# A change to a kernel

A Trainium2 kernel in raw Bass. Each change is traced through the code before it is run; then its result is given, and at the end why.

## The inputs

From the reference program:

~~~python
D_MODEL = 1024
BATCH = 1
SEQ = 512
DEPTH = 1
MEM_LEN = 256
ATTN_HEADS = 16
ATTN_KV_HEADS = 4
HEAD_DIM = 64
WINDOW = 128
BLOCK = 128
SSD_EXPAND = 2
D_INNER = SSD_EXPAND * D_MODEL
SSD_HEAD_DIM = 64
SSD_HEADS = D_INNER // SSD_HEAD_DIM
SSD_GROUPS = 8
D_STATE = 128
CONV_K = 5
CHUNK = 128
X_HEADS = 4
X_HEAD_DIM = 128
D_FF = 4 * D_MODEL
EPS = 1e-6
Q_W = ATTN_HEADS * HEAD_DIM
KV_W = ATTN_KV_HEADS * HEAD_DIM
BC_W = SSD_GROUPS * D_STATE
XBC_W = D_INNER + 2 * BC_W
DT_W = 2 * SSD_HEADS
GATE_W = 2 * D_MODEL
OFF_K = Q_W
OFF_V = OFF_K + KV_W
OFF_Z = OFF_V + KV_W
OFF_XBC = OFF_Z + D_INNER
OFF_DT = OFF_XBC + XBC_W
OFF_GATE = OFF_DT + DT_W
D_IN_PROJ = OFF_GATE + GATE_W
CHUNK_2 = 64
ROPE_THETA = 10000.0
A_HEADS = 8
A_DK = 64
A_DV = 64
CONV_K_2 = 4
B_HEADS = 8
B_KV_HEADS = 2
B_HD = 64
IDX_HEADS = 8
IDX_HD = 64
TOPK_MAX = 256
N_GROUPS = 4
EXPERTS_PER_GROUP = 4
N_EXPERTS = N_GROUPS * EXPERTS_PER_GROUP
TOPK_IN_GROUP = 2
D_EXPERT = 256
A_QK_W = A_HEADS * A_DK
def setup_inputs(seed=0):
    out = dict(first_inputs(seed))
    for name, value in second_inputs(seed + 1).items():
        if name != "x":
            out[name + "_2"] = value
    return out
def setup_inputs(seed=0):
    import zlib
    import numpy as np
    out = dict(_drawn_inputs(seed))
    spreads = {}
    factors = {'attn_sink': 7.432,
     'conv_b': 2.708,
     'd_skip': 3.666,
     'norm_cross': 5.583,
     'norm_mem': 5.48,
     'b_gate_2': 5.098,
     'a_norm_g_2': 3.445,
     'b_router_group_2': 27.217,
     'b_router_expert_2': 12.046,
     'final_norm_g_2': 8.0,
     'norm_ffn': 3.907,
     'norm2_g_2': 3.138}
    for name, (base, spread) in spreads.items():
        noise = np.random.default_rng([zlib.crc32(name.encode()), seed]).standard_normal(out[name].shape)
        drawn = base * np.exp(spread * noise) if base else spread * noise
        out[name] = jnp.asarray(drawn.astype(out[name].dtype))
    for name, factor in factors.items():
        out[name] = (out[name] * factor).astype(out[name].dtype)
    return out
~~~

## The kernel

This version passes the check below. Parts that the changes do not touch are left out, as marked.

~~~python
from contextlib import ExitStack
import numpy as np
import concourse.bass as bass
from concourse import mybir
ALU = mybir.AluOpType
ACT = mybir.ActivationFunctionType
F32 = mybir.dt.float32
I32 = mybir.dt.int32
F32R = mybir.dt.float32r
AX = mybir.AxisListType
P = 128
T = 512
NT = T // P
D = 1024
DC = D // P
BANK = 512
EPS = 1e-6
WIDE = 256
NEG = -1e30
MEM = 256
HEADS, KV_HEADS, HD = 16, 4, 64
D_INNER, SSD_HEADS, GROUPS, D_STATE, TAPS = 2048, 32, 8, 128, 5
GH = SSD_HEADS // GROUPS
GW = D_INNER // GROUPS
X_HEADS, XD = 4, 128
D_FF = 4096
OFF_K = HEADS * HD
OFF_V = OFF_K + KV_HEADS * HD
OFF_Z = OFF_V + KV_HEADS * HD
OFF_XBC = OFF_Z + D_INNER
OFF_DT = OFF_XBC + D_INNER + 2 * GROUPS * D_STATE
OFF_GATE = OFF_DT + 2 * SSD_HEADS
AH, AD, TAPS_2 = 8, 64, 4
BH, BKV = 8, 2
# ... lines 35 to 47 left out
    def __init__(self, tensor):
        self.hi, self.lo = tensor[:, 0], tensor[:, 1]
    def shaped(self, chunks, n):
        part = Pair.__new__(Pair)
        part.hi, part.lo = (t.rearrange("p a b -> p (a b)")[:, 0:chunks * n].rearrange("p (a b) -> p a b", a=chunks)
                            for t in (self.hi, self.lo))
        return part
class Core:
    def __init__(self, nc, ctx):
        self.nc, self.ctx = nc, ctx
        self.ps = ctx.enter_context(nc.psum_tensor("ps", [P, 8, BANK], F32))
        self.ring = ctx.enter_context(nc.sbuf_tensor("ring", [P, 2, 4096], F32))
# ... lines 60 to 62 left out
        self.top = 0
        self.pairs = 0
        self.landed = [self.semaphore(f"raw_weights_landed_{s}") for s in range(Project.RAW)]
        self.raw_count = [0] * Project.RAW
        self.hi_made = self.semaphore("weights_hi_made")
        self.split = self.semaphore("weights_split")
        self.pair_hi = self.semaphore("activation_hi_made")
        self.pair_made = self.semaphore("activation_split")
        self.unit_ready = self.semaphore("product_ready")
        self.unit_stored = {e: self.semaphore(f"product_stored_{e}") for e in ("act", "dve")}
        self.followed = self.semaphore("product_followed")
        self.slots = self.units = self.chunks = self.follows = 0
        self.stored = {"act": 0, "dve": 0}
        self.fence = {e: self.semaphore(f"stage_done_{e}") for e in ("pe", "act", "dve", "pool")}
    def semaphore(self, name):
        return self.ctx.enter_context(self.nc.semaphore(name))
    def take_pair(self, chunks, n):
        size = 2 * chunks * n
        self.top = -(-self.top // 8) * 8
        assert self.top + size <= self.arena_size, (self.top, size)
        t = self.nc.alloc_sbuf_tensor_at(f"pair_{self.pairs}", [P, 2, chunks, n], F32R,
                                         offset=self.arena_at + 4 * self.top)
# ... lines 85 to 90 stand in the diff
        v = self.arena[:, self.top:self.top + n]
        self.top += n
        if len(shape) == 2:
            v = v.rearrange("p (a b) -> p a b", a=shape[0])
        elif len(shape) == 3:
            v = v.rearrange("p (a b c) -> p a b c", a=shape[0], b=shape[1])
        elif len(shape) == 4:
            v = v.rearrange("p (a b c d) -> p a b c d", a=shape[0], b=shape[1], c=shape[2])
        return v
    def finish(self, eng, name):
        eng.drain().then_inc(self.fence[name], 1)
    def begin(self, eng, stage):
        if stage:
            for other in self.fence.values():
                eng.wait_ge(other, stage)
def product(nc, out, lhs, rhs, start, stop):
    nc.tensor.matmul(out, lhs[1], rhs[0], start=start, stop=False)
    nc.tensor.matmul(out, lhs[0], rhs[1], start=False, stop=False)
# ... lines 109 to 127 stand in the diff
        chunks = follows = 0
        self.slot0, self.unit0, self.stored0 = core.slots, core.units, dict(core.stored)
        if start:
            core.chunks += start[2]
        self.chunk0, self.follow0, self.landed0 = core.chunks, core.follows, list(core.raw_count)
        for j in jobs:
            for i in range(j.slots):
                first = len(self.units)
                step = dict(j=j, i=i, first=first, needs=dict(count) if j.needs and i == 0 else None,
# ... lines 137 to 145 left out
        self.count, self.chunks, self.follows = count, chunks, follows
# ... lines 147 to 152 left out
        core.chunks += repeat * chunks
        core.follows += repeat * follows
# ... lines 155 to 160 stand in the diff
        with eng.Fori(0, self.repeat) as r:
# ... lines 162 to 166 left out
    def sync(self, sp):
        core = self.core
        if self.slot0:
            sp.wait_ge(core.split, self.slot0)
        if self.repeat == 1:
# ... lines 172 to 178 stand in the diff
            self.rounds(sp, lambda r: [self.load(sp, k, r) for k in range(self.n)])
# ... lines 180 to 192 left out
    def split_hi(self, act, k, r):
        core, n = self.core, self.width(k)
        par = k % self.RAW
        act.wait_ge(core.landed[par], self.landed0[par] + 16 * (k // self.RAW + 1) + 16 // self.RAW * self.n * r)
        act.activation(self.pair.hi[:, k % 2, 0:n], self.raw(k)[:, 0:n], ACT.Copy).then_inc(core.hi_made, 1)
    def split_lo(self, dve, k, r):
        core, n = self.core, self.width(k)
# ... lines 200 to 228 left out
    def source_lo(self, dve, k, r):
        if k < self.n and self.plan[k]["source"]:
            step = self.plan[k]
# ... lines 232 to 236 left out
    def multiply(self, pe, k, r):
        core, nc = self.core, self.core.nc
        step = self.plan[k]
        j, first = step["j"], step["first"]
        pe.wait_ge(core.split, self.slot0 + k + 1 + r * self.n)
        self.wait_needs(pe, step, r)
        w = [t[:, k % 2, 0:j.kc * j.cols].rearrange("p (k n) -> p k n", k=j.kc) for t in (self.pair.hi, self.pair.lo)]
        a = (j.act.hi, j.act.lo)
        for u in range(j.per_slot):
            m = first + u
            bank = m % self.BANKS
            if m >= self.BANKS or self.repeat > 1:
# ... lines 249 to 252 left out
                pe.wait_ge(core.unit_stored[e], self.stored0[e] + c + r * self.count[e])
                if f > 0:
                    pe.wait_ge(core.followed, self.follow0 + f + r * self.follows)
                else:
                    assert not self.units[m - self.BANKS][2] or m < self.BANKS and self.repeat == 1
# ... lines 258 to 263 stand in the diff
                    mm = product(nc, core.ps[0:width, bank, 0:j.nt], [x[:, c, u * P:u * P + width] for x in w],
                                 [x[:, c, 0:j.nt] for x in a], **flags)
# ... lines 266 to 277 stand in the diff
                    e, c, _ = self.units[m - j.per_slot]
                    eng.wait_ge(core.unit_stored[e], self.stored0[e] + c + r * self.count[e])
                j.store(eng, i, u, core.ps[:, m % self.BANKS, :], r).then_inc(core.unit_stored[name], 1)
            elif j.follow:
                eng.wait_ge(core.unit_stored["act"], self.stored0["act"] + self.units[m][1] + r * self.count["act"])
                j.follow(eng, i, u, r).then_inc(core.followed, 1)
        if k + 2 < self.n or self.repeat > 1:
            if name == "act":
                eng.wait_ge(core.unit_ready, self.unit0 + first + j.per_slot + r * len(self.units))
# ... lines 287 to 289 left out
        if k + 1 < self.n and self.plan[k + 1]["source"]:
            if name == "act":
                eng.wait_ge(core.unit_ready, self.unit0 + first + j.per_slot + r * len(self.units))
# ... lines 293 to 295 left out
    def scalar(self, act):
        self.split_hi(act, 0, 0)
        assert not (self.plan[0]["source"] and self.repeat > 1)
        self.start_hi(act)
# ... lines 300 to 305 stand in the diff
        self.start_lo(dve)
# ... lines 307 to 316 stand in the diff
def columns_of(w, kc, width, base=0, row0=0):
    view = w.rearrange("(k p) n -> p k n", p=P)
    return lambda i, r: view[:, row0:row0 + kc, base + i * width:base + (i + 1) * width]
def feature_norm(core, stage, src, gain, dst, nt=T):
    nc, ps = core.nc, core.ps
    mark = core.top
    sq = core.take(DC, nt)
    v, r, a = core.take(nt), core.take(nt), core.take(nt)
    core.top = mark
    squares, summed, var_ready, root_ready = core.norm_sems
    k = core.norms
    core.norms += 1
    def scalar(act):
        for c in range(DC):
            act.activation(sq[:, c, :], src[:, c, :], ACT.Square).then_inc(squares, 1)
        act.wait_ge(var_ready, k + 1)
        act.activation(r, v, ACT.Sqrt).then_inc(root_ready, 1)
    def tensor(pe):
        for c in range(DC):
            pe.wait_ge(squares, DC * k + c + 1)
            mm = nc.tensor.matmul(ps[:, 4, 0:nt], core.ones, sq[:, c, :], start=c == 0, stop=c == DC - 1)
        mm.then_inc(summed, 1)
    def vector(dve):
        dve.wait_ge(summed, k + 1)
        dve.tensor_scalar(v, ps[:, 4, 0:nt], 1.0 / D, EPS, ALU.mult, ALU.add).then_inc(var_ready, 1)
        dve.wait_ge(root_ready, k + 1)
        newton_rsqrt(core, dve, v, r, a)
        for c in range(DC):
# ... lines 345 to 350 stand in the diff
    dve.tensor_tensor(a, r, r, ALU.mult)
    dve.drain()
    dve.tensor_tensor(a, a, v, ALU.mult)
    dve.drain()
    dve.tensor_scalar(a, a, -0.5, 1.5, ALU.mult, ALU.add)
    dve.drain()
    dve.tensor_tensor(r, r, a, ALU.mult)
    dve.drain()
def mixer_kernel(nc, IN, out, debug):
    with ExitStack() as ctx:
        core = Core(nc, ctx)
        ps = core.ps
# ... lines 363 to 368 stand in the diff
        PROWS = 3
        rows = core.take(PROWS, P)
        cols = core.take(PROWS * P)
        col = {}
        pieces, at = [], 0
        for name, n in (("norm_mix", 8), ("norm_cross", 8), ("norm_mem", 8), ("norm_ffn", 8), ("norm_final", 8),
# ... lines 375 to 381 left out
            done = 0
            while done < n:
                m = min(n - done, P - at % P)
                pieces.append((rows[at % P:at % P + m, at // P, :], flat[done:done + m, :]))
                done, at = done + m, at + m
        assert at <= PROWS * P
        x_at = core.top
        xT = core.take(DC, T)
        hT = core.take(DC, T)
# ... lines 391 to 398 left out
        def stage_load():
            mark = core.top
# ... lines 401 to 419 left out
            def vector(dve):
                dve.memset(rows, 0.0).then_inc(s_prow, 1)
                for c in range(DC // 2):
                    dve.wait_ge(s_turned, c + 1)
                    dve.tensor_copy(xT[:, c, :], ps[:, c, :]).then_inc(s_copied, 1)
                dve.wait_ge(s_turned, DC + 1)
                dve.tensor_copy(cols, ps[:, 0, 0:PROWS * P]).then_inc(s_made, 1)
            def scalar(act):
                for c in range(DC // 2, DC):
                    act.wait_ge(s_turned, c + 1)
                    act.activation(xT[:, c, :], ps[:, c, :], ACT.Copy)
            def tensor(pe):
# ... lines 432 to 437 left out
                pe.wait_ge(s_small, 16 * len(pieces))
# ... lines 439 to 443 left out
        s_turned_to = sem("activations_turned")
        turns = [0]
        def turn(src, dst, chunks, nt=T):
            base = turns[0]
            turns[0] += chunks
            def tensor(pe):
                for c in range(chunks):
                    for t in range(nt // P):
                        mm = nc.tensor.transpose(ps[:, c, t * P:(t + 1) * P], src[:, t, c * P:(c + 1) * P], core.ident)
                    mm.then_inc(s_turned_to, 1)
            def vector(dve):
                for c in range(chunks):
# ... lines 456 to 474 stand in the diff
            return lambda eng, i, u, acc, r: eng.tensor_tensor(dst[:, i * per_slot + u, :], acc,
                                                               dst[:, i * per_slot + u, :], ALU.add)
        def gate_store(dst, bias=None):
            def store(eng, i, u, acc, r):
                m = i * 2 + u
                return eng.activation(dst[:, m, :], acc, ACT.Sigmoid, bias=0.0 if bias is None else bias[:, m:m + 1])
            return store
        def times_store(dst, gate, per_slot=2):
# ... lines 483 to 486 left out
        def add_times_store(dst, gate, scratch, per_slot=2, wait=None):
            def store(eng, i, u, acc, r):
                m = i * per_slot + u
                if wait:
                    eng.wait_ge(*wait)
                eng.tensor_tensor(scratch[:, u % 2, :], acc, gate[:, m, :], ALU.mult)
                eng.drain()
                return eng.tensor_tensor(dst[:, m, :], dst[:, m, :], scratch[:, u % 2, :], ALU.add)
            return store
        def broadcast(src, n):
# ... lines 497 to 503 stand in the diff
            v = core.take(NT, KV_HEADS * HD)
            W = 3 * P
            dist = core.take(W)
            dist2 = core.take(W)
            sink = core.take(HEADS)
            above = core.top
            attn = core.take(NT, D)
# ... lines 511 to 516 stand in the diff
                for half in range(2):
                    for copy in range(2):
                        ins = eng.activation(kd[64 * copy:64 * copy + 64, 2 * u + half, :],
                                             acc[64 * half:64 * half + 64, :], ACT.Copy)
                return ins
# ... lines 522 to 536 stand in the diff
             out_stored) = mix_sems
            first_sp = first["sp"]
            def sync(sp):
                sp.dma_start(sink, broadcast(IN["attn_sink"], HEADS)).then_inc(s_sink, 16)
                first_sp(sp)
            first["sp"] = sync
            def pool(gp):
# ... lines 544 to 549 left out
                gp.affine_select(out=dist2, in_=dist2, compare_op=ALU.is_ge, fill=1e32, base=2 * P,
                                 pattern=[[-1, W]], channel_multiplier=1)
# ... lines 552 to 643 stand in the diff
                dve.tensor_scalar(a, x, -1.0, None, ALU.mult)
# ... lines 645 to 666 left out
            def scalar(act):
                act.wait_ge(r0, base + 1)
                act.activation(u, u, ACT.Exp).then_inc(r1, 1)
            return vector, scalar
        ssdT = None
        def stages_ssd():
            mark = core.top
# ... lines 674 to 676 left out
            H = SSD_HEADS
# ... lines 678 to 681 left out
            whole = core.take(2, NT, H)
            bias, alog = core.take(2, H), core.take(2, H)
# ... lines 684 to 689 left out
            s_par, sp0, sp1, s_a, s_exp, s_a_ready, s_sums = (
# ... lines 691 to 701 stand in the diff
            def sync(sp):
                core.begin(sp, before)
# ... lines 704 to 711 stand in the diff
                for c in range(NT):
# ... lines 713 to 722 left out
                                                       in1=alog[:, d, :], op0=ALU.mult, op1=ALU.mult)
# ... lines 724 to 732 stand in the diff
                soft_a(act)
                act.wait_ge(s_sums, 1)
                flat = lambda t: t.rearrange("p d c h -> p (d c h)")
# ... lines 736 to 744 stand in the diff
                for bank, masks in ((0, (LE, GE)), (1, (core.ones, core.ones)), (2, (GT, LT))):
# ... lines 746 to 1119 left out
            def ssd_pool(gp):
                with gp.Fori(0, GROUPS) as g:
                    def steps(n):
# ... lines 1123 to 1145 left out
                    ins.then_inc(diag_done, 1)
# ... lines 1147 to 1175 stand in the diff
            memT = core.take(DC, MEM)
# ... lines 1177 to 1180 left out
            pr, pt = core.take(3, MEM), core.take(2, MEM)
            U = X_HEADS * NT
            shift, total, den = (core.take(U) for _ in range(3))
            above = core.top
            mt = core.take(MT, D)
            s_mem, normed = sem("memory_landed"), sem("cross_probs_normed")
            (scores_ready, scores_read, shift_ready, probs_ready, probs_turned, turned_copied, out_ready,
             out_stored) = mix_sems
            U0 = HEADS * NT
            before = len(stages)
# ... lines 1191 to 1284 left out
        ROUNDS = 4
# ... lines 1286 to 1359 left out
            def scalar(act):
                act.wait_ge(pads, 1)
                first_act(act)
            first["act"] = scalar
            first_dve = first["dve"]
            def vector(dve):
                dve.memset(up[:, :, 0:PAD], 0.0).then_inc(pads, 1)
                first_dve(dve)
# ... lines 1368 to 1877 left out
            def vector(dve):
                first_dve(dve)
                angle_vector(dve)
# ... lines 1881 to 2074 left out
        def stages_moe():
# ... lines 2076 to 2247 left out
            yield Project(core, weights, [j for e in range(PER) for j in expert(e)] +
                               [down(IN["w_exp_down_2"][0].rearrange("e f n -> (e f) n"), expT)],
                               repeat=ROUNDS, start=(hP, hT, DC)).programs()
        def stages_store():
            mark = core.top
# ... lines 2253 to 2256 left out
            def tensor(pe):
                for c in range(DC):
                    for t in range(NT):
                        mm = nc.tensor.transpose(ps[:, c, t * P:(t + 1) * P], hT[:, c, t * P:(t + 1) * P], core.ident)
                    mm.then_inc(f_turned, 1)
            def vector(dve):
                for c in range(0, DC, 2):
                    dve.wait_ge(f_turned, c + 1)
                    dve.tensor_copy(final[:, :, c * P:(c + 1) * P], ps[:, c, :].rearrange("p (t n) -> p t n", t=NT))
            def scalar(act):
                for c in range(1, DC, 2):
                    act.wait_ge(f_turned, c + 1)
                    act.activation(final[:, :, c * P:(c + 1) * P], ps[:, c, :].rearrange("p (t n) -> p t n", t=NT),
                                   ACT.Copy)
            yield dict(pe=tensor, dve=vector, act=scalar)
            before = len(stages)
# ... lines 2273 to 2277 left out
            yield dict(sp=sync)
# ... lines 2279 to 2299 stand in the diff
        for st in stages_ssd():
            run(st)
        core.top = mark2 = core.top - DC * T
# ... lines 2303 to 2312 left out
        core.top = mark2
        for st in stages_moe():
            run(st)
        core.top = mark2
# ... lines 2317 to 2359 left out
    arrays, IN = {}, {}
# ... lines 2361 to 2363 left out
        IN[name] = nc.dram_tensor(f"in_{name}", a.shape, mybir.dt.from_np(a.dtype), kind="ExternalInput").ap()
# ... lines 2365 to 2372 left out
~~~

## The check

Each version is built for the chip and then run in the instruction-level simulator with its race detector on. The run must end, and the outputs must be finite and agree with the reference within bounds. A version can fail by a data race, a semaphore race, a deadlock, NaN or inf, wrong values, a read of memory that it has not written, or a refusal by the build. The simulator fills memory that was never written with NaN and refuses most reads of bytes that still belong to an earlier tile.

## Change 1, to the kernel above

~~~diff
--- before.py
+++ after.py
@@ -85,6 +85,11 @@
         self.pairs += 1
         self.top += size
         return Pair(t)
+    def pair_at(self, at, chunks, n):
+        top, self.top = self.top, at
+        pair = self.take_pair(chunks, n)
+        self.top = top
+        return pair
     def take(self, *shape):
         n = int(np.prod(shape))
         assert self.top + n <= self.arena_size, (self.top, n)
@@ -109,19 +114,28 @@
     return nc.tensor.matmul(out, lhs[0], rhs[0], start=False, stop=stop)
 class Job:
     def __init__(self, kind, weights, act, kc, cols, slots, store, on="act", nt=T, needs=False, source=None,
-                 follow=None, with_last=False):
+                 follow=None, with_last=False, fresh=None):
         self.kind, self.weights, self.act, self.kc, self.cols = kind, weights, act, kc, cols
         self.slots, self.store, self.on, self.nt, self.needs = slots, store, on, nt, needs
-        self.source, self.follow, self.with_last = source, follow, with_last
+        self.source, self.follow, self.with_last, self.fresh = source, follow, with_last, fresh
         self.per_slot = -(-cols // P) if kind == "features" else nt // P
         assert kc * cols <= Project.SLOT
         assert not follow or on == "act"
+class Beside:
+    def __init__(self, steps, **engines):
+        self.steps, self.engines = steps, engines
+        self.done = dict.fromkeys(engines, 0)
+    def upto(self, name, eng, n):
+        while name in self.engines and self.done[name] < min(n, self.steps):
+            self.engines[name](eng, self.done[name])
+            self.done[name] += 1
 class Project:
     BANKS = 4
     SLOT = 2048
     RAW = 4
-    def __init__(self, core, weights, jobs, repeat=1, start=None, params=None):
+    def __init__(self, core, weights, jobs, repeat=1, start=None, params=None, lead=None, beside=None, between_loads=None):
         self.core, self.repeat, self.pair, self.start = core, repeat, weights, start
+        self.lead, self.beside, self.between_loads = lead or {}, beside, between_loads
         self.plan, self.units = [], []
         self.params = params
         count = {"act": 0, "dve": 0}
@@ -155,6 +169,15 @@
         for e in count:
             core.stored[e] += repeat * count[e]
         assert repeat == 1 or (self.n % self.RAW == 0 and len(self.units) % self.BANKS == 0)
+        assert not beside or repeat == 1
+        self.pieces = sum(p["j"].per_slot * p["j"].kc for p in self.plan)
+    def steps_by(self, pieces):
+        return -(-self.beside.steps * pieces // self.pieces)
+    def aside(self, name, eng, pieces):
+        if self.beside:
+            self.beside.upto(name, eng, self.steps_by(pieces))
+    def pieces_before(self, k, u):
+        return sum(p["j"].per_slot * p["j"].kc for p in self.plan[:k]) + u * self.plan[k]["j"].kc
     def rounds(self, eng, body):
         if self.repeat == 1:
             return body(0)
@@ -172,7 +195,11 @@
             for k in range(self.n):
                 if k == self.RAW and self.params:
                     self.params(sp)
+                if self.between_loads:
+                    self.between_loads(sp, k)
                 self.load(sp, k, 0)
+            if self.between_loads:
+                self.between_loads(sp, self.n)
             if self.n <= self.RAW and self.params:
                 self.params(sp)
         else:
@@ -258,6 +285,8 @@
             for c in range(j.kc):
                 if step["source"] and u == 0:
                     pe.wait_ge(core.pair_made, self.chunk0 + step["chunks"] + c + 1 + r * self.chunks)
+                if j.fresh is not None and step["i"] == 0 and u == 0:
+                    pe.wait_ge(core.pair_made, j.fresh + c + 1)
                 flags = dict(start=c == 0, stop=c == j.kc - 1)
                 if j.kind == "features":
                     width = min(P, j.cols - u * P)
@@ -266,12 +295,15 @@
                 else:
                     mm = product(nc, core.ps[:, bank, 0:j.cols], [x[:, c, u * P:(u + 1) * P] for x in a],
                                  [x[:, c, :] for x in w], **flags)
-            mm.then_inc(core.unit_ready, 1)
+                if c == j.kc - 1:
+                    mm.then_inc(core.unit_ready, 1)
+                self.aside("pe", pe, self.pieces_before(k, u) + c + 1)
     def put(self, eng, name, k, r):
         core, step = self.core, self.plan[k]
         j, i, first = step["j"], step["i"], step["first"]
         for u in range(j.per_slot):
             m = first + u
+            self.aside(name, eng, self.pieces_before(k, u + 1))
             if j.on == name:
                 eng.wait_ge(core.unit_ready, self.unit0 + m + 1 + r * len(self.units))
                 if j.with_last:
@@ -300,6 +332,8 @@
         self.source_hi(act, 0, 0)
         if self.n > 1:
             self.split_hi(act, 1, 0)
+        if "act" in self.lead:
+            self.lead["act"](act)
         self.rounds(act, lambda r: [self.put(act, "act", k, r) for k in range(self.n)])
     def vector(self, dve):
         self.split_lo(dve, 0, 0)
@@ -307,10 +341,14 @@
         self.source_lo(dve, 0, 0)
         if self.n > 1:
             self.split_lo(dve, 1, 0)
+        if "dve" in self.lead:
+            self.lead["dve"](dve)
         self.rounds(dve, lambda r: [self.put(dve, "dve", k, r) for k in range(self.n)])
     def tensor(self, pe):
         if self.start:
             pe.wait_ge(self.core.pair_made, self.chunk0)
+        if "pe" in self.lead:
+            self.lead["pe"](pe)
         self.rounds(pe, lambda r: [self.multiply(pe, k, r) for k in range(self.n)])
     def programs(self):
         return dict(sp=self.sync, pe=self.tensor, act=self.scalar, dve=self.vector)
@@ -345,6 +383,45 @@
             dve.scalar_tensor_tensor(out=dst[:, c, :], in0=src[:, c, :], scalar=gain[:, c:c + 1], in1=r,
                                      op0=ALU.mult, op1=ALU.mult)
     return dict(act=scalar, pe=tensor, dve=vector)
+def norm_pair(core, src, gain, whole, pair, may_write):
+    nc, ps, nt = core.nc, core.ps, T
+    sq = core.take(DC, nt)
+    v, r, a = core.take(nt), core.take(nt), core.take(nt)
+    squares, summed, var_ready, root_ready = core.norm_sems
+    k = core.norms
+    core.norms += 1
+    chunk0 = core.chunks
+    core.chunks += DC
+    scaled0 = core.scaled_count
+    core.scaled_count += DC
+    def scalar(act):
+        for c in range(DC):
+            act.activation(sq[:, c, :], src[:, c, :], ACT.Square).then_inc(squares, 1)
+        act.wait_ge(var_ready, k + 1)
+        act.activation(r, v, ACT.Sqrt).then_inc(root_ready, 1)
+        act.wait_ge(*may_write)
+        for c in range(DC):
+            act.wait_ge(core.scaled, scaled0 + c + 1)
+            act.activation(pair.hi[:, c, :], whole[:, c, :], ACT.Copy).then_inc(core.pair_hi, 1)
+    def tensor(pe):
+        for c in range(DC):
+            pe.wait_ge(squares, DC * k + c + 1)
+            mm = nc.tensor.matmul(ps[:, 4, 0:nt], core.ones, sq[:, c, :], start=c == 0, stop=c == DC - 1)
+        mm.then_inc(summed, 1)
+    def vector(dve):
+        dve.wait_ge(summed, k + 1)
+        dve.tensor_scalar(v, ps[:, 4, 0:nt], 1.0 / D, EPS, ALU.mult, ALU.add).then_inc(var_ready, 1)
+        dve.wait_ge(root_ready, k + 1)
+        newton_rsqrt(core, dve, v, r, a)
+        for c in range(DC + 1):
+            if c < DC:
+                dve.scalar_tensor_tensor(out=whole[:, c, :], in0=src[:, c, :], scalar=gain[:, c:c + 1], in1=r,
+                                         op0=ALU.mult, op1=ALU.mult).then_inc(core.scaled, 1)
+            if c:
+                dve.wait_ge(core.pair_hi, chunk0 + c)
+                dve.tensor_tensor(pair.lo[:, c - 1, :], whole[:, c - 1, :], pair.hi[:, c - 1, :].bitcast(F32),
+                                  ALU.subtract).then_inc(core.pair_made, 1)
+    return dict(act=scalar, pe=tensor, dve=vector), chunk0
 def newton_rsqrt(core, dve, v, r, a):
     dve.reciprocal(r, r)
     dve.drain()
@@ -363,6 +440,7 @@
         sem = core.semaphore
         core.norm_sems = [core.semaphore(n) for n in ("squares_ready", "squares_summed", "variance_ready", "root_ready")]
         core.norms = 0
+        core.scaled, core.scaled_count = core.semaphore("norm_scaled"), 0
         core.ident = core.take(P)
         core.ones = core.take(P)
         LE, GT, LT, GE = (core.take(P) for _ in range(4))
@@ -456,19 +534,21 @@
                     dve.wait_ge(s_turned_to, base + c + 1)
                     dve.tensor_copy(dst[:, c, :], ps[:, c, 0:nt])
             return dict(pe=tensor, dve=vector)
-        def project(jobs, params=None):
+        def project(jobs, params=None, lead=None, beside=None, between_loads=None):
             mark = core.top
-            n = max(j.source.shape[1] * j.source.shape[2] for j in jobs)
-            act, weights = core.take_pair(1, n), core.take_pair(2, Project.SLOT)
+            n = max([j.source.shape[1] * j.source.shape[2] for j in jobs if j.source is not None] or [0])
+            act, weights = n and core.take_pair(1, n), core.take_pair(2, Project.SLOT)
             core.top = mark
             last = None
             for j in jobs:
+                if j.act:
+                    continue
                 same = j.source is last
                 last = j.source
                 j.act = act.shaped(j.kc, j.nt)
                 if same:
                     j.source = None
-            return Project(core, weights, jobs, params=params).programs()
+            return Project(core, weights, jobs, params=params, lead=lead, beside=beside, between_loads=between_loads).programs()
         def copy_store(dst, scale=1.0, per_slot=2):
             return lambda eng, i, u, acc, r: eng.activation(dst[:, i * per_slot + u, :], acc, ACT.Copy, scale=scale)
         def add_store(dst, per_slot=2):
@@ -497,7 +577,13 @@
             return bass.AP(src.tensor, src.offset, [[0, P], [1, n]])
         mix_sems = [sem(f"attention_{n}") for n in ("scores_ready", "scores_read", "shift_ready", "probs_ready",
                                                     "probs_turned", "turned_copied", "mix_ready", "mix_stored")]
+        x_parked = nc.dram_tensor("x_parked", (P, DC, T), F32, kind="Internal").ap()
+        gate_parked = nc.dram_tensor("gate_parked", (P, DC, T), F32, kind="Internal").ap()
+        s_x_parked = sem("x_stream_parked")
+        s_gate_parked = [sem(f"gate_parked_{n}") for n in range(2)]
+        hP1 = core.pair_at(x_at, DC, T)
         def stage_attention():
+            gate = core.take(DC, T)
             mark = core.top
             qT = core.take(DC, T)
             kd = core.take(KV_HEADS, T)
@@ -511,6 +597,8 @@
             s, pr, pt = core.take(3, W), core.take(3, W), core.take(2, W)
             U = HEADS * NT
             top, shift, total, esink, den = (core.take(U) for _ in range(5))
+            staged = core.take(2, T)
+            beside_at = core.top
             core.top = above
             w = IN["w_in"][0]
             def k_store(eng, i, u, acc, r):
@@ -522,15 +610,18 @@
             def dt_store(eng, i, u, acc, r):
                 n = 2 * SSD_HEADS
                 return eng.activation(dt_raw[:, u * n:(u + 1) * n], acc[:, 0:n], ACT.Copy)
-            jobs = [Job("features", columns_of(w, DC, 256), None, DC, 256, 4, copy_store(qT, HD ** -0.5),
-                             source=hT),
-                    Job("features", columns_of(w, DC, 256, OFF_K), None, DC, 256, 1, k_store, source=hT),
-                    Job("tokens", columns_of(w, DC, 256, OFF_V), None, DC, 256, 1,
-                             lambda eng, i, u, acc, r: eng.activation(v[:, u, :], acc[:, 0:256], ACT.Copy),
-                             source=hT),
-                    Job("tokens", columns_of(w, DC, WIDE, OFF_DT), None, DC, WIDE, 1, dt_store,
-                        source=hT)]
-            first = project(jobs)
+            lead, fresh = norm_pair(core, xT, col["norm_mix"], hT, hP1, (s_x_parked, 16))
+            jobs = [Job("features", columns_of(w, DC, 256), hP1, DC, 256, 4, copy_store(qT, HD ** -0.5),
+                        fresh=fresh),
+                    Job("features", columns_of(w, DC, 256, OFF_K), hP1, DC, 256, 1, k_store),
+                    Job("tokens", columns_of(w, DC, 256, OFF_V), hP1, DC, 256, 1,
+                             lambda eng, i, u, acc, r: eng.activation(v[:, u, :], acc[:, 0:256], ACT.Copy)),
+                    Job("tokens", columns_of(w, DC, WIDE, OFF_DT), hP1, DC, WIDE, 1, dt_store)]
+            before = len(stages)
+            def park_x(sp):
+                core.begin(sp, before)
+                sp.dma_start(x_parked, xT).then_inc(s_x_parked, 16)
+            first = project(jobs, params=park_x, lead=lead)
             core.top = mark
             s_sink, s_dist, sum_ready = sem("sink_landed"), sem("distances_made"), sem("sums_ready")
             (scores_ready, scores_read, shift_ready, probs_ready, probs_turned, turned_copied, out_ready,
@@ -552,92 +643,108 @@
                 gp.drain().then_inc(s_dist, 1)
             first["pool"] = pool
             units = [(h, b, max(0, b - 1), min(NT, b + 2)) for h in range(HEADS) for b in range(NT)]
-            def tensor(pe):
-                for u in range(U + 3):
-                    if u < U:
-                        h, b, k0, k1 = units[u]
-                        r = 64 * (h % 2)
-                        if u >= 3:
-                            pe.wait_ge(scores_read, u - 2)
-                        nc.tensor.matmul(ps[:, u % 3, 0:(k1 - k0) * P], qT[r:r + 64, h // 2, b * P:(b + 1) * P],
-                                         kd[r:r + 64, h // 4, k0 * P:k1 * P], start=True, stop=True)\
-                            .then_inc(scores_ready, 1)
-                    if 2 <= u <= U + 1:
-                        n = u - 2
-                        h, b, k0, k1 = units[n]
-                        pe.wait_ge(probs_ready, n + 1)
-                        if n >= 2:
-                            pe.wait_ge(turned_copied, n - 1)
-                        for k in range(k1 - k0):
-                            mm = nc.tensor.transpose(ps[:, 3 + n % 2, k * P:(k + 1) * P],
-                                                     pr[:, n % 3, k * P:(k + 1) * P], core.ident)
-                        mm.then_inc(probs_turned, 1)
+            def tensor(pe, u):
+                if u < U:
+                    h, b, k0, k1 = units[u]
+                    r = 64 * (h % 2)
+                    if u >= 2:
+                        pe.wait_ge(scores_read, u - 1)
+                    nc.tensor.matmul(ps[:, 4 + u % 2, 0:(k1 - k0) * P], qT[r:r + 64, h // 2, b * P:(b + 1) * P],
+                                     kd[r:r + 64, h // 4, k0 * P:k1 * P], start=True, stop=True)\
+                        .then_inc(scores_ready, 1)
+                if 2 <= u <= U + 1:
+                    n = u - 2
+                    h, b, k0, k1 = units[n]
+                    pe.wait_ge(probs_ready, n + 1)
+                    if n >= 1:
+                        pe.wait_ge(turned_copied, n)
+                    for k in range(k1 - k0):
+                        mm = nc.tensor.transpose(ps[:, 6, k * P:(k + 1) * P], pr[:, n % 3, k * P:(k + 1) * P],
+                                                 core.ident)
+                    mm.then_inc(probs_turned, 1)
+                if u >= 3:
+                    n = u - 3
+                    h, b, k0, k1 = units[n]
+                    pe.wait_ge(turned_copied, n + 1)
+                    if n >= 1:
+                        pe.wait_ge(out_stored, n)
+                    for k in range(k1 - k0):
+                        mm = nc.tensor.matmul(ps[:, 7, n % 2 * HD:(n % 2 + 1) * HD], pt[:, n % 2, k * P:(k + 1) * P],
+                                              v[:, k0 + k, (h // 4) * HD:(h // 4 + 1) * HD],
+                                              start=k == 0, stop=k == k1 - k0 - 1)
+                    mm.then_inc(out_ready, 1)
+            def vector(dve, u):
+                if u == 0:
+                    dve.wait_ge(s_dist, 1)
+                    dve.tensor_tensor(dist, dist, dist2, ALU.max)
+                    dve.drain()
+                    dve.wait_ge(s_sink, 16)
+                if u < U:
+                    h, b, k0, k1 = units[u]
+                    n = (k1 - k0) * P
+                    w0 = (k0 - b + 1) * P
+                    dve.wait_ge(scores_ready, u + 1)
                     if u >= 3:
-                        n = u - 3
-                        h, b, k0, k1 = units[n]
-                        pe.wait_ge(turned_copied, n + 1)
-                        if n >= 2:
-                            pe.wait_ge(out_stored, n - 1)
-                        for k in range(k1 - k0):
-                            mm = nc.tensor.matmul(ps[:, 5 + n % 2, 0:HD], pt[:, n % 2, k * P:(k + 1) * P],
-                                                  v[:, k0 + k, (h // 4) * HD:(h // 4 + 1) * HD],
-                                                  start=k == 0, stop=k == k1 - k0 - 1)
-                        mm.then_inc(out_ready, 1)
-            def vector(dve):
-                dve.wait_ge(s_dist, 1)
-                dve.tensor_tensor(dist, dist, dist2, ALU.max)
-                dve.drain()
-                dve.wait_ge(s_sink, 16)
-                for u in range(U + 3):
-                    if u < U:
-                        h, b, k0, k1 = units[u]
-                        n = (k1 - k0) * P
-                        w0 = (k0 - b + 1) * P
-                        dve.wait_ge(scores_ready, u + 1)
-                        if u >= 3:
-                            dve.wait_ge(probs_ready, u - 2)
-                        dve.scalar_tensor_tensor(out=s[:, u % 3, 0:n], in0=dist[:, w0:w0 + n],
-                                                 scalar=-(2.0 ** (-8.0 * (h + 1) / HEADS)),
-                                                 in1=ps[:, u % 3, 0:n], op0=ALU.mult, op1=ALU.add)\
-                            .then_inc(scores_read, 1)
-                        dve.drain()
-                        dve.tensor_reduce(top[:, u:u + 1], s[:, u % 3, 0:n], AX.X, ALU.max)
-                        dve.drain()
-                        dve.tensor_scalar(shift[:, u:u + 1], top[:, u:u + 1], sink[:, h:h + 1], -1.0,
-                                          ALU.max, ALU.mult).then_inc(shift_ready, 1)
+                        dve.wait_ge(probs_ready, u - 2)
+                    dve.scalar_tensor_tensor(out=s[:, u % 3, 0:n], in0=dist[:, w0:w0 + n],
+                                             scalar=-(2.0 ** (-8.0 * (h + 1) / HEADS)),
+                                             in1=ps[:, 4 + u % 2, 0:n], op0=ALU.mult, op1=ALU.add)\
+                        .then_inc(scores_read, 1)
+                    dve.drain()
+                    dve.tensor_reduce(top[:, u:u + 1], s[:, u % 3, 0:n], AX.X, ALU.max)
+                    dve.drain()
+                    dve.tensor_scalar(shift[:, u:u + 1], top[:, u:u + 1], sink[:, h:h + 1], -1.0,
+                                      ALU.max, ALU.mult).then_inc(shift_ready, 1)
+                if u >= 3:
+                    n = u - 3
+                    h, b = units[n][:2]
+                    dve.wait_ge(sum_ready, n + 1)
+                    dve.tensor_tensor(den[:, n:n + 1], total[:, n:n + 1], esink[:, n:n + 1], ALU.add)
+                    dve.drain()
+                    dve.reciprocal(den[:, n:n + 1], den[:, n:n + 1])
+                    dve.drain()
+                    dve.wait_ge(out_ready, n + 1)
+                    dve.tensor_scalar(attn[:, b, h * HD:(h + 1) * HD], ps[:, 7, n % 2 * HD:(n % 2 + 1) * HD],
+                                      den[:, n:n + 1], None, ALU.mult).then_inc(out_stored, 1)
+            def scalar(act, u):
+                if u == 0:
+                    act.wait_ge(s_sink, 16)
+                if u < U:
+                    h, b, k0, k1 = units[u]
+                    n = (k1 - k0) * P
+                    act.wait_ge(shift_ready, u + 1)
                     if u >= 3:
-                        n = u - 3
-                        h, b = units[n][:2]
-                        dve.wait_ge(sum_ready, n + 1)
-                        dve.tensor_tensor(den[:, n:n + 1], total[:, n:n + 1], esink[:, n:n + 1], ALU.add)
-                        dve.drain()
-                        dve.reciprocal(den[:, n:n + 1], den[:, n:n + 1])
-                        dve.drain()
-                        dve.wait_ge(out_ready, n + 1)
-                        dve.tensor_scalar(attn[:, b, h * HD:(h + 1) * HD], ps[:, 5 + n % 2, 0:HD],
-                                          den[:, n:n + 1], None, ALU.mult).then_inc(out_stored, 1)
-            def scalar(act):
-                act.wait_ge(s_sink, 16)
-                for u in range(U + 2):
-                    if u < U:
-                        h, b, k0, k1 = units[u]
-                        n = (k1 - k0) * P
-                        act.wait_ge(shift_ready, u + 1)
-                        if u >= 3:
-                            act.wait_ge(probs_turned, u - 2)
-                        act.activation(pr[:, u % 3, 0:n], s[:, u % 3, 0:n], ACT.Exp, bias=shift[:, u:u + 1],
-                                       accum_out=total[:, u:u + 1]).then_inc(probs_ready, 1)
-                        act.activation(esink[:, u:u + 1], sink[:, h:h + 1], ACT.Exp, bias=shift[:, u:u + 1])\
-                            .then_inc(sum_ready, 1)
-                    if u >= 2:
-                        n = u - 2
-                        h, b, k0, k1 = units[n]
-                        act.wait_ge(probs_turned, n + 1)
-                        if n >= 2:
-                            act.wait_ge(out_ready, n - 1)
-                        act.activation(pt[:, n % 2, 0:(k1 - k0) * P], ps[:, 3 + n % 2, 0:(k1 - k0) * P], ACT.Copy)\
-                            .then_inc(turned_copied, 1)
-            return first, dict(pe=tensor, dve=vector, act=scalar), attn
+                        act.wait_ge(probs_turned, u - 2)
+                    act.activation(pr[:, u % 3, 0:n], s[:, u % 3, 0:n], ACT.Exp, bias=shift[:, u:u + 1],
+                                   accum_out=total[:, u:u + 1]).then_inc(probs_ready, 1)
+                    act.activation(esink[:, u:u + 1], sink[:, h:h + 1], ACT.Exp, bias=shift[:, u:u + 1])\
+                        .then_inc(sum_ready, 1)
+                if 2 <= u <= U + 1:
+                    n = u - 2
+                    h, b, k0, k1 = units[n]
+                    act.wait_ge(probs_turned, n + 1)
+                    if n >= 2:
+                        act.wait_ge(out_ready, n - 1)
+                    act.activation(pt[:, n % 2, 0:(k1 - k0) * P], ps[:, 6, 0:(k1 - k0) * P], ACT.Copy)\
+                        .then_inc(turned_copied, 1)
+            def park_store(eng, i, u, acc, r):
+                m = 2 * i + u
+                if m >= 2:
+                    eng.wait_ge(s_gate_parked[m % 2], 16 * (m // 2))
+                return eng.activation(staged[:, m % 2, :], acc, ACT.Sigmoid)
+            act0 = core.stored["act"]
+            def store_gates(sp, k):
+                for m in ((2 * k - 12, 2 * k - 11) if k < 8 else range(4, 8)):
+                    if m >= 0:
+                        sp.wait_ge(core.unit_stored["act"], act0 + m + 1)
+                        sp.dma_start(gate_parked[:, m, :], staged[:, m % 2, :]).then_inc(s_gate_parked[m % 2], 16)
+            core.top = beside_at
+            gates = project([
+                Job("features", columns_of(w, DC, 256, OFF_GATE + D), hP1, DC, 256, 4, park_store),
+                Job("features", columns_of(w, DC, 256, OFF_GATE), hP1, DC, 256, 4, gate_store(gate))],
+                beside=Beside(U + 3, pe=tensor, dve=vector, act=scalar), between_loads=store_gates)
+            core.top = mark
+            return first, gates, attn, gate
         def softplus(x, u, a, b, ready, base, act_too):
             r0, r1 = ready
             def vector(dve):
@@ -691,11 +798,10 @@
                 sem(n) for n in ("ssd_parameters_landed", "softplus_arg", "softplus_exp", "a_log_exp", "decay_exp",
                                  "log_decays_ready", "decay_sums_ready"))
             before = len(stages)
-            parked = nc.dram_tensor("parked", (2, P, DC, T), F32, kind="Internal").ap()
-            s_parked, s_unparked, s_h_hi = sem("streams_parked"), sem("streams_back"), sem("ssd_input_hi_made")
+            parked = nc.dram_tensor("parked", (P, DC, T), F32, kind="Internal").ap()
+            s_parked, s_unparked = sem("streams_parked"), sem("streams_back")
             here = core.top
-            core.top = x_at
-            hP = core.take_pair(DC, T)
+            hP = hP1
             core.top = merged_at
             wP = core.take_pair(2, DC * P)
             core.top = here
@@ -704,8 +810,7 @@
                 sp.dma_start(bias.rearrange("p d h -> p (d h)"), broadcast(IN["dt_bias"], 2 * H)).then_inc(s_par, 16)
                 sp.dma_start(alog.rearrange("p d h -> p (d h)"), broadcast(IN["a_log"], 2 * H)).then_inc(s_par, 16)
                 sp.dma_start(dskip, broadcast(IN["d_skip"], H)).then_inc(s_par, 16)
-                sp.dma_start(parked[0], xT).then_inc(s_parked, 16)
-                sp.dma_start(parked[1], merged).then_inc(s_parked, 16)
+                sp.dma_start(parked, merged).then_inc(s_parked, 16)
             soft_v, soft_a = softplus(raw, u_, a_, b_, (sp0, sp1), 0, None)
             def decay_vector(dve):
                 dve.wait_ge(s_par, 48)
@@ -724,9 +829,6 @@
                 ins.then_inc(s_a_ready, 1)
                 dve.wait_ge(s_exp, 1)
                 dve.tensor_tensor(wst, wst, dt, ALU.mult)
-                for c in range(DC):
-                    dve.wait_ge(s_h_hi, c + 1)
-                    dve.tensor_tensor(hP.lo[:, c, :], hT[:, c, :], hP.hi[:, c, :].bitcast(F32), ALU.subtract)
             def decay_scalar(act):
                 act.wait_ge(s_par, 48)
                 act.activation(alog, alog, ACT.Exp).then_inc(s_a, 1)
@@ -736,9 +838,7 @@
                 act.activation(flat(into), ps[:, 0, 0:2 * NT * H], ACT.Exp)
                 act.activation(flat(whole), ps[:, 1, 0:2 * NT * H], ACT.Exp)
                 act.activation(flat(wst), ps[:, 2, 0:2 * NT * H], ACT.Exp).then_inc(s_exp, 1)
-                act.wait_ge(s_parked, 32)
-                for c in range(DC):
-                    act.activation(hP.hi[:, c, :], hT[:, c, :], ACT.Copy).then_inc(s_h_hi, 1)
+                act.wait_ge(s_parked, 16)
             def decay_tensor(pe):
                 pe.wait_ge(s_a_ready, 1)
                 n = NT * H
@@ -1147,29 +1247,27 @@
                     for n in range(4, 8):
                         steps(n)
             ssd = dict(sp=ssd_sync, pe=ssd_tensor, act=ssd_scalar, dve=ssd_vector, pool=ssd_pool)
-            def whole_again(dve):
-                for c in range(DC):
-                    dve.tensor_tensor(hT[:, c, :], hP.hi[:, c, :].bitcast(F32), hP.lo[:, c, :].bitcast(F32), ALU.add)
             def unpark(sp):
-                core.begin(sp, before + 3)
-                sp.dma_start(merged, parked[1]).then_inc(s_unparked, 16)
-                sp.dma_start(xT, parked[0]).then_inc(s_unparked, 16)
+                core.begin(sp, before + 2)
+                for parked_half in s_gate_parked:
+                    sp.wait_ge(parked_half, 64)
+                sp.dma_start(gate, gate_parked).then_inc(s_unparked, 16)
+                sp.dma_start(merged, parked).then_inc(s_unparked, 16)
+                sp.dma_start(xT, x_parked).then_inc(s_unparked, 16)
             gate = core.arena[:, inner:inner + DC * T].rearrange("p (a b) -> p a b", a=DC)
             core.top = inner + DC * T
             scratch = core.take(2, T)
             w_branch = IN["w_ssd_branch"][0]
             join = project(
-                [Job("features", columns_of(w, DC, 256, OFF_GATE + D), None, DC, 256, 4, gate_store(gate),
-                          source=hT)] +
                 [Job("features", columns_of(w_branch, DC, 256, row0=c), None, DC, 256, 4,
-                     add_times_store(merged, gate, scratch, wait=(s_unparked, 32)), on="dve",
+                     add_times_store(merged, gate, scratch, wait=(s_unparked, 48)), on="dve",
                      source=ssdT[:, c:c + DC, :])
                  for c in (0, DC)] +
                 [Job("features", columns_of(IN["w_out"][0], DC, 256), None, DC, 256, 4, add_store(xT),
                           on="dve", source=merged, needs=True)],
                 params=unpark)
             core.top = mark
-            return dict(sp=sync, pe=decay_tensor, act=decay_scalar, dve=decay_vector), ssd, dict(dve=whole_again), join
+            return dict(sp=sync, pe=decay_tensor, act=decay_scalar, dve=decay_vector), ssd, join
         def stages_cross():
             mark = core.top
             MT = MEM // P
@@ -2279,21 +2377,16 @@
         stages = []
         run = stages.append
         run(stage_load())
-        run(feature_norm(core, 1, xT, col["norm_mix"], hT))
         dt_raw = core.take(NT * 2 * SSD_HEADS)
         merged_at = core.top
         merged = core.take(DC, T)
         mark2 = core.top
-        proj_qkv, attention, attn = stage_attention()
+        proj_qkv, attention, attn, gate = stage_attention()
         run(proj_qkv)
         run(attention)
-        mark = core.top
         attnT = core.take(DC, T)
-        gate = core.take(DC, T)
         run(turn(attn, attnT, DC))
-        w1 = IN["w_in"][0]
         run(project([
-            Job("features", columns_of(w1, DC, 256, OFF_GATE), None, DC, 256, 4, gate_store(gate), source=hT),
             Job("features", columns_of(IN["w_attn_branch"][0], DC, 256), None, DC, 256, 4,
                      times_store(merged, gate), on="dve", source=attnT)]))
         core.top = mark2
~~~

### Trace

**Step 1, the hunks.**
- `pair_at`: places a Pair at a given arena offset.
- `Job.fresh`, `Beside`, and new Project arguments `lead`, `beside`, `between_loads`.
- `sync`: calls `between_loads` before each load and once after the last.
- `multiply`: `fresh` waits on `pair_made`; `aside` after each chunk.
- `put`: `aside` before each unit. `scalar`, `vector`, `tensor`: run `lead`.
- `norm_pair`: sq, v, r, a, PSUM bank 4, `core.scaled`, `pair_hi`, `pair_made`.
- `project`: jobs may bring their own `act`.
- Attention: DRAM `x_parked` and `gate_parked`, their semaphores, `hP1` at `x_at`, arena `gate` and `staged`; banks become 4/5, 6, 7; its loops become steps beside a gate projection.
- SSD: parks merged only; hP is `hP1`; `whole_again` goes; `unpark` brings three tensors back.
- Main: norm stage and gate job removed; attnT follows `gate`.

**Step 2, norm_pair in place.** `hP1` takes 2*8*512 = 8192 words at `x_at`, so hi covers xT and lo covers hT. Can hi[c] overwrite xT[c] too soon? ACT has `act.wait_ge(*may_write)` for the parking DMA, then `act.wait_ge(core.scaled, scaled0 + c + 1)`, so the DMA and DVE have both read it. The squares were read before `var_ready`. lo[c-1] overwrites whole[c-1] element by element, after `pair_hi` reaches chunk0+c. That also orders DVE behind its own earlier write, through ACT. Closed.

**Step 3, counts and start of the first project.** `fresh` is chunk0, and PE's first unit waits for fresh+1..fresh+8. The project's own chunk0 is read later and includes those 8. There are 4+1+1+1 = 7 slots, so `park_x` runs at k=4. Loads 0..3 precede it and need no lead. `core.begin(sp, before)` has before=1, so stage_load has finished xT. Splits 0 and 1 precede the lead, so no cycle forms. The norm matmul in bank 4 is outside banks 0..3.

**Step 4, attention steps.** U=64, so there are 67 steps. The project has 8 slots, 2 units each, kc 8: 128 pieces. PE after piece 8 has done ceil(67*8/128)=5 steps, and ACT and DVE do 5 before unit 0. At 128 all three reach 67.
- Can PE step u block? `scores_read` u-1 comes from DVE step u-2; `probs_ready` u-1 from ACT step u-2; `turned_copied` u-2 from ACT step u-1; `out_stored` u-3 from DVE step u-1. All are earlier steps.
- DVE step u needs PE step u and older ACT steps. ACT step u needs DVE step u, and `probs_turned` u-1 from PE step u.
- Last trip u=66: PE needs `turned_copied` 64, given by ACT step 65; DVE stores n=63.

Slot k+2 is split in `put(k)` after the steps that PE finishes in slot k. PE reaches slot 2 only after 9 steps, matching DVE and ACT. No cycle.

**Step 5, PSUM and rotating buffers.** Banks 4/5 are rewritten after unit u-2 is read. Bank 6 waits for the preceding copy. Bank 7 has two halves, but `out_stored` n orders the whole bank, so PE never writes while DVE reads. A new start in bank 7 clears only a finished group's bits. Projection groups remain in banks 0..3. pt waits `out_ready` n-1, pr waits `probs_turned` u-2, s waits `probs_ready` u-2. Each holds.

**Step 6, parked gates while they are stored.** SP issues m=0,1 at k=6, m=2,3 at k=7, m=4..7 at k=8. Unit 2 waits `s_gate_parked[0]` ≥ 16. SP reaches k=6 after loads 4 and 5, which need only splits 0 and 1. Unit 4 waits 32, unit 6 waits 48; the needed DMAs are issued by then. There is no deadlock, and `staged` is not overwritten inside this job. Each parity totals 64.

**Step 7, parked gates after the stage.** Who waits for the DMAs that read `staged` for m=6 and m=7? ACT's last wait is 16*(7//2)=48, which covers m=4 and 5. The value 64 is waited for only in `unpark`, by SP, in the join. `finish` drains compute engines; the fences are pe, act, dve and pool, none of which waits for these DMAs.

Who writes those bytes next? Count words from `mark` after gate:
- qT 4096, kd 2048, v 1024, dist and dist2 768, sink 16: `above` is 7952.
- attn ends at 12048; s, pr, pt add 3072, giving 15120; five U vectors add 320.
- `staged` is [15440, 16464), with halves meeting at 15952.

The branch projection has attnT at [0, 4096), its act pair of 8192 words at [4096, 12288), and its weights pair at [12288, 20480). Hi slots are [12288, 14336) and [14336, 16384); lo slot 0 starts at 16384. With kc=8 and cols=256 each slot is filled. So `split_hi(act, 1, 0)` writes [14336, 16384), over all of `staged[0]` and most of `staged[1]`, and `split_lo` of slot 0 touches the last 80 words.

**Step 8, can another wait order it?** ACT's split waits on `landed`, raised by a ring load that SP issued after the parking DMAs. The Trainium skill's DMA page says completion is not FIFO per issuing engine and directs that the needed DMA's own semaphore be awaited. A later load's count therefore gives no completion for m=6 or 7. The stored-unit semaphores precede the DMAs and say nothing about their reads. The turn stage adds compute only. Hence DMA read against ACT write has no ordering edge. Real timing leaves eight units and the turn between them, so values would probably be right, but the race remains.

**Step 9, the remaining places.** `x_parked` is awaited. merged is parked, and ACT waits 16 before wP's later use. `before + 2` covers decay and ssd, so `unpark` starts after hP's readers. Its three DMAs total 48, which `wait=(s_unparked, 48)` requires before DVE reads gate, merged or xT. The parked D-offset gate goes to SSD and the other to attention, as before. `whole_again`'s only shown reader, the gate job, is gone. For space, the attention peak is about mark + 16464 + 8192 words; the arena size is in left-out lines, so the limit cannot be formed. Whether left-out main lines use the removed `mark` or `w1` is not shown.

**Step 10, weighing.** The steps, counts and banks close. The open place is `staged` for m=6,7: its DMA reads are unordered against the weight split of the attention-branch projection. The overlap is certain by address. A race report is the forecast; the doubt is whether the detector credits order within SP's queue.

Verdict before the run: it fails with a data race (chance of passing: 30 in 100).

### Result

The version passed the check. It also gave the right result on a Trainium2 chip.

## Why change 1 passed

A near version failed with a semaphore race:

~~~text
SemaphoreRace: Activation (I-14504) waits for semaphore $138 gate_parked >= 16, which can be met by SP (I-127) (incremented it to 16) and also by SP (I-129) (incremented it to 32): on hardware the wait may pass after either.
~~~

From that version to this one:

~~~diff
--- before.py
+++ after.py
@@ -580,7 +580,9 @@
         x_parked = nc.dram_tensor("x_parked", (P, DC, T), F32, kind="Internal").ap()
         gate_parked = nc.dram_tensor("gate_parked", (P, DC, T), F32, kind="Internal").ap()
-        s_x_parked, s_gate_parked = sem("x_stream_parked"), sem("gate_parked")
+        s_x_parked = sem("x_stream_parked")
+        s_gate_parked = [sem(f"gate_parked_{n}") for n in range(2)]
         hP1 = core.pair_at(x_at, DC, T)
         def stage_attention():
+            gate = core.take(DC, T)
             mark = core.top
             qT = core.take(DC, T)
@@ -596,5 +598,4 @@
             U = HEADS * NT
             top, shift, total, esink, den = (core.take(U) for _ in range(5))
-            gate = core.take(DC, T)
             staged = core.take(2, T)
             beside_at = core.top
@@ -730,5 +731,5 @@
                 m = 2 * i + u
                 if m >= 2:
-                    eng.wait_ge(s_gate_parked, 16 * (m - 1))
+                    eng.wait_ge(s_gate_parked[m % 2], 16 * (m // 2))
                 return eng.activation(staged[:, m % 2, :], acc, ACT.Sigmoid)
             act0 = core.stored["act"]
@@ -737,5 +738,5 @@
                     if m >= 0:
                         sp.wait_ge(core.unit_stored["act"], act0 + m + 1)
-                        sp.dma_start(gate_parked[:, m, :], staged[:, m % 2, :]).then_inc(s_gate_parked, 16)
+                        sp.dma_start(gate_parked[:, m, :], staged[:, m % 2, :]).then_inc(s_gate_parked[m % 2], 16)
             core.top = beside_at
             gates = project([
@@ -1249,4 +1250,6 @@
             def unpark(sp):
                 core.begin(sp, before + 2)
+                for parked_half in s_gate_parked:
+                    sp.wait_ge(parked_half, 64)
                 sp.dma_start(gate, gate_parked).then_inc(s_unparked, 16)
                 sp.dma_start(merged, parked).then_inc(s_unparked, 16)
~~~

The easiest place to break was the reuse of the two `staged` halves. With one counter, the near version issued the stores of m=0 and m=1 with only a wait for unit 1 between them, and none for the first store's completion. Unit 2 then waited for `16 * (m - 1)` = 16, and the message says that either I-127 or I-129 can meet it. The wait could pass on the wrong half's store.

Here `eng.wait_ge(s_gate_parked[m % 2], 16 * (m // 2))` gives each half its own counter. SP issues m=2 only after `sp.wait_ge(core.unit_stored["act"], act0 + m + 1)`, and ACT makes unit 2 only after half 0 has reached 16. The same holds for m=4 at 32 and m=6 at 48, and likewise for the odd half. Each counter therefore has one store in flight. The DMA page advises this arrangement: one semaphore per in-flight slot.

The last two stores have no direct wait before the branch weights overwrite `staged`. The overwriting ACT copy waits for `core.landed`, raised by later SP loads. The DMA page says that, in one queue of one SDMA engine, a later descriptor's completion guarantees that earlier ones have finished reading. Both copies have 128 partitions outermost, so likely all 16 engines take part. That the checker credits this order is also likely; the message does not show it.

The trace in hindsight. Step 8 went wrong. It took "completion is not FIFO per issuing engine" to mean that a later load's count says nothing about the store's reads. That warning concerns a later DMA on fewer engines, such as k=1. Here only a read of `staged` has to precede ACT's write, and the page gives exactly that guarantee per engine and queue. The 128-partition `gate_parked[:, m, :]` and the `(k p) n -> p k n` weight view with p=128 pointed to the same 16 engines. The overlap in step 7 is real, but it is ordered.

Step 6 tested the counts 16, 32 and 48 only for deadlock and overwriting. It never asked whether different increments could meet one wait, which was the risk the near version shows.

Step 4 also miscounts: 9 steps end slot 0, while PE enters slot 2 after 32 pieces, ceil(67*32/128) = 17 steps. Its conclusion of no cycle survives, since slot 2's split is issued in `put(0)`, before the later steps.

To carry over. When DMAs drain a two-slot staging buffer, check that every increment a wait does not count is ordered after that wait or after the increments it counts; one semaphore per slot with one DMA in flight is one way. When a later load's semaphore precedes a reuse, ask whether only the earlier DMA's read must be finished, and whether both run in one queue on the same engines.
